# A change to a kernel

A Trainium2 kernel in raw Bass. Each change is traced through the code before it is run; then its result is given, and at the end why.

## The inputs

From the reference program:

~~~python
D_MODEL = 1024
BATCH = 1
SEQ = 512
DEPTH = 1
N_META = 16
ATT_HEADS = 4
ATT_HEAD_DIM = 64
ATT_V_DIM = 2 * ATT_HEAD_DIM
REC_HEADS = 4
REC_DK = 128
REC_DV = 128
ATT_WIDTH = ATT_HEADS * ATT_V_DIM
REC_WIDTH = REC_HEADS * REC_DV
MIX_WIDTH = ATT_WIDTH + REC_WIDTH
COL_SIZES = (
    ATT_HEADS * 2 * ATT_HEAD_DIM,
    ATT_HEADS * 2 * ATT_HEAD_DIM,
    ATT_WIDTH,
    REC_HEADS * REC_DK,
    REC_HEADS * REC_DK,
    REC_WIDTH,
    REC_WIDTH,
)
IN_COLS = sum(COL_SIZES)
SPLIT_POINTS = tuple(int(v) for v in np.cumsum(COL_SIZES)[:-1])
Q_BLOCK = 128
REC_CHUNK = 64
ROPE_THETA = 10000.0
PEER_HEADS = 8
PEER_QUERY_DIM = 256
N_KEYS = 128
N_EXPERTS = N_KEYS * N_KEYS
PEER_TOPK = 16
PEER_BLOCK = 128
EPS = 1e-6
EXPAND = 2
D_MIX = EXPAND * D_MODEL
D_SSD = D_MIX // 2
D_MLA = D_MIX - D_SSD
SSD_HEAD_DIM = 64
SSD_HEADS = D_SSD // SSD_HEAD_DIM
SSD_GROUPS = 2
SSD_HPG = SSD_HEADS // SSD_GROUPS
SSD_STATE = 128
CONV_WIDTH = 4
CHUNK = 128
MLA_HEADS = 8
D_FF = 2816
def setup_inputs(seed=0):
    out = dict(first_inputs(seed))
    for name, value in second_inputs(seed + 1).items():
        if name != "x":
            out[name + "_2"] = value
    return out
def setup_inputs(seed=0):
    import zlib
    import numpy as np
    out = dict(_drawn_inputs(seed))
    spreads = {}
    factors = {'rec_norm_w': 3.631,
     'diff_lambda_k2': 6.195,
     'diff_subln_w': 2.832,
     'final_norm_w': 2.75,
     'norm_ffn1_2': 2.745,
     'conv_b_2': 7.426,
     'd_skip_2': 28.158,
     'ssd_norm_w_2': 9.423,
     'q_norm_w_2': 8.0,
     'kv_norm_w_2': 3.312,
     'mla_norm_w_2': 9.015,
     'norm_ffn2_2': 3.38}
    for name, (base, spread) in spreads.items():
        noise = np.random.default_rng([zlib.crc32(name.encode()), seed]).standard_normal(out[name].shape)
        drawn = base * np.exp(spread * noise) if base else spread * noise
        out[name] = __import__('jax').numpy.asarray(drawn.astype(out[name].dtype))
    for name, factor in factors.items():
        out[name] = (out[name] * factor).astype(out[name].dtype)
    return out
~~~

## The kernel

This version passes the check below. Parts that the changes do not touch are left out, as marked.

~~~python
import math
from contextlib import ExitStack
import concourse.bass as bass
import numpy as np
from concourse import mybir
F32 = mybir.dt.float32
F32R = mybir.dt.float32r
U32 = mybir.dt.uint32
I32 = mybir.dt.int32
ALU = mybir.AluOpType
ACT = mybir.ActivationFunctionType
AX = mybir.AxisListType
P = 128
D = 1024
KC = D // P
T = 512
TT = T // P
# ... lines 18 to 20 left out
BANK = 512
EPS = 1e-6
NEG = -3.0e38
LOWEST = -3.4e38
AH, AHD, AV = 4, 64, 128
RH, RK = 4, 128
SUB = 16
LAM0 = 0.2
PH, TOPK, NK = 8, 16, 128
# ... lines 30 to 32 left out
SH, SHD, SG, SN = 16, 64, 2, 128
HPG = SH // SG
MH, NOPE, ROPE, MV = 8, 64, 32, 128
QKD = NOPE + ROPE
QL, KVL = 384, 256
class Chain:
    def __init__(self, engine, semaphore, start):
        self.engine, self.semaphore, self.count, self.base = engine, semaphore, start, 0
    def link(self, instruction):
        self.count += 1
        instruction.then_inc(self.semaphore, 1)
        self.engine.wait_ge(self.semaphore, self.base + self.count)
class Core:
    def __init__(self, nc, ctx):
        self.nc, self.ctx, self.steps, self.sems = nc, ctx, {}, {}
    def sem(self, name):
        if name not in self.sems:
            self.sems[name] = [self.nc.alloc_semaphore(name=numbered(name)), 0]
        return self.sems[name][0]
# ... lines 52 to 60 left out
class Signal:
    def __init__(self, core, name):
        self.core, self.name, self.handle = core, name, core.sem(name)
        self.base = core.sems[name][1]
    def at(self, n):
        return self.base + n
    def used(self, n):
        self.core.sems[self.name][1] = self.base + n
NAMES = {}
LIMIT = 229344
# ... lines 71 to 73 left out
def sbuf(nc, ctx, name, shape, dtype=F32):
    return ctx.enter_context(nc.sbuf_tensor(numbered(name), shape, dtype))
class Scratch:
    def __init__(self, nc, offset, end=None):
        self.nc, self.offset, self.end = nc, offset, end
    def sbuf(self, name, shape, dtype=F32):
        made = self.nc.alloc_sbuf_tensor_at(numbered(name), shape, dtype, offset=self.offset)
        self.offset += math.prod(shape[1:]) * 4 + 31 & ~31
        assert self.end is None or self.offset <= self.end, (name, self.offset, self.end)
        return made
def psum(nc, ctx, name, shape):
    return ctx.enter_context(nc.psum_tensor(numbered(name), shape, F32))
class Parts:
    def __init__(self, core, ctx, name, shape, scratch=None):
        def own(part):
            return sbuf(core.nc, ctx, part, shape, F32R) if scratch is None else scratch.sbuf(part, shape, F32R)
        self.high = own(f"{name}_high")
        self.low = own(f"{name}_low")
# ... lines 92 to 95 left out
def norm_to_features(core, x, ident, feat, scale, bias=None, meta=None, rstd_out=None, scratch=None, ahead=None):
    nc = core.nc
    first = NM if meta is not None else 0
# ... lines 99 to 102 left out
        sq = own("norm_sq", [P, 2, D])
        ss = own("norm_ss", [P, TT + 1])
        rstd = own("norm_rstd", [P, TT + 1])
        diag = own("norm_diag", [P, TT + 1, P])
        full = own("norm_full", [P, 4, T])
        banks = [psum(nc, ctx, f"norm_bank{i}", [P, BANK]) for i in range(7)]
        mbank = psum(nc, ctx, "norm_meta", [P, KC * NM])
        ss_clear, sq_done, sq_dve, ms_ready, rstd_ready, diag_ready, turned, whole, high, low = [
            Signal(core, f"norm_{n}") for n in ("ss_clear", "sq_done", "sq_dve", "ms_ready", "rstd_ready", "diag_ready",
                                                "turned", "whole", "high", "low")]
# ... lines 113 to 269 left out
    def __init__(self, source, wide, ranges, outs, k0=0, width=P):
        self.source, self.wide, self.ranges, self.outs = source, wide, ranges, outs
        self.k0, self.width = k0, width
def feature_slab(source, b, ranges, first):
    return Slab(source[b], False, ranges, list(range(first, first + len(ranges))))
def token_slabs(source, ranges, first, width=BANK):
    return [Slab(source[:, k:k + 2, :], True, ranges, list(range(first, first + len(ranges))), k, width)
            for k in range(0, KC, 2)]
class Weights:
    RAW = 3
    def __init__(self, core, ctx, name, slabs, rooms=None, ring=2):
        self.slabs, self.n, self.RING = slabs, len(slabs), ring
        if rooms is None:
            self.raw = sbuf(core.nc, ctx, f"{name}_raw", [P, self.RAW, D])
            self.w = Parts(core, ctx, f"{name}_w", [P, self.RING, D])
        else:
            self.raw = rooms[0].sbuf(f"{name}_raw", [P, self.RAW, D])
            self.w = Parts(core, ctx, f"{name}_w", [P, self.RING, D], rooms[1])
        self.arrived = [Signal(core, f"{name}_in{i}") for i in range(self.RAW)]
        self.high, self.low, self.used = [Signal(core, f"{name}_{n}") for n in ("high", "low", "used")]
        self.loaded = self.split = 0
# ... lines 291 to 295 left out
    def load(self, sp, n):
        slab, slot = self.slabs[n], n % self.RAW
        if n >= self.RAW:
            sp.wait_ge(self.low.handle, self.low.at(n - self.RAW + 1))
        dst = self.view(self.raw, slot, slab) if slab.wide else self.raw[:, slot, :]
        sp.dma_start(dst, slab.source).then_inc(self.arrived[slot].handle, 16)
    def split_high(self, act, n):
        ring, size = self.arrived[n % self.RAW], self.taken(self.slabs[n])
# ... lines 304 to 309 left out
        size = self.taken(self.slabs[n])
# ... lines 311 to 313 left out
    def load_first(self, sp):
        for n in range(self.RAW):
            self.load(sp, n)
        self.loaded = self.RAW
    def high_first(self, act):
        for n in range(self.RING):
            self.split_high(act, n)
    def low_first(self, dve):
        for n in range(self.RING):
            self.split_low(dve, n)
        self.split = self.RING
# ... lines 325 to 334 left out
def project(core, feat, weights, moves, beside=None, beside_dve=None, before_moves=None, beside_act=None, beside_pe=None,
            banks_used=8):
    nc = core.nc
    BANKS = banks_used
    slabs = weights.slabs
# ... lines 340 to 342 left out
        out_done, moved = [Signal(core, f"proj_{n}") for n in ("out_done", "moved")]
        low, used, taken = weights.low, weights.used, weights.taken
# ... lines 345 to 411 left out
    slabs, moves = [], []
# ... lines 413 to 427 left out
def projection_and_attention(core, t, dram, feat, weights, moves, gate_at, late_at):
    nc = core.nc
    ACH = 768
    PARTS = 9 * D // ACH
    N_ADA = PARTS * KC
    scale = AHD ** -0.5
# ... lines 434 to 436 left out
    slabs = weights.slabs
# ... lines 438 to 445 left out
    with ExitStack() as ctx:
# ... lines 447 to 462 left out
        turn_bank = psum(nc, ctx, "rot_bank", [P, 2, BANK])
# ... lines 464 to 472 left out
        out_done, moved = [core.sem(f"proj_{n}") for n in ("out_done", "moved")]
        mask_in = core.sem("mask_in")
        scored, max_ready, exp_done, weighed, turned, turned_moved, summed, out_moved = [
            core.sem(f"att_{n}") for n in ("scored", "max", "exp", "weighed", "turned", "turned_moved", "summed", "out_moved")]
        low, used = weights.low, weights.used
# ... lines 478 to 578 left out
            def sums(u):
                h, i = units[u]
                pe.wait_ge(turned_moved, 2 * u + 2)
                v = slice(h * AV, (h + 1) * AV)
                pe.matmul(out_bank, w_meta[:, u % 2, :], t.tm_meta[:, 0, v], start=True, stop=False)
                for j in range(i + 1):
                    last = pe.matmul(out_bank, w_turned[:, u % 2, j, :], t.tm[:, 0, j, v], start=False, stop=(j == i))
                last.then_inc(summed, 1)
# ... lines 587 to 607 left out
            def move(e):
                for dst, rows, cols in moves[e]:
                    last = act.activation(dst, bank_of(e)[rows, cols], ACT.Copy)
                last.then_inc(moved, 1)
# ... lines 612 to 660 left out
        def _(dve):
# ... lines 662 to 683 left out
            def maxima(u):
                for half in range(2):
# ... lines 686 to 688 left out
                    diag = parts[-1][0][:, parts[-1][2] - P:parts[-1][2]]
# ... lines 690 to 718 left out
            for u in range(N):
# ... lines 720 to 724 left out
                modulation(ADA_PLAIN + (N_ADA - ADA_PLAIN) * (u + 1) // N)
# ... lines 726 to 733 stand in the diff
    BR = 4
# ... lines 735 to 741 stand in the diff
        row_i = room.sbuf("row_i", [P, P], I32)
        col_i = room.sbuf("col_i", [P, P], I32)
# ... lines 744 to 761 stand in the diff
        l_done, l_moved, l_copied = [core.sem(f"gla_{n}") for n in ("l_done", "l_moved", "l_copied")]
        k_turned, k_moved, s_summed, s_ready, o_summed = [
            core.sem(f"scan_{n}") for n in ("k_turned", "k_moved", "s_summed", "s_ready", "o_summed")]
# ... lines 765 to 770 stand in the diff
            return slice(0, NM) if m == 0 else slice(NM + (m - 1) * P, NM + m * P)
        def size(m):
            return NM if m == 0 else P
        def values(m):
            return t.tm_meta[:, 1, :] if m == 0 else t.tm[:, 1, m - 1, :]
# ... lines 776 to 785 left out
        @block.sync
# ... lines 787 to 792 stand in the diff
            pool.iota(col_i[:, :], pattern=[[1, P]], base=0, channel_multiplier=0).then_inc(counted, 1)
# ... lines 794 to 797 left out
        def _(act):
            act.activation(k, k, ACT.Sigmoid).then_inc(sigmoids, 1)
            act.activation(q, q, ACT.Silu).then_inc(sigmoids, 1)
            act.activation(t.rg[:, 0:2, :], t.rg[:, 0:2, :], ACT.Silu).then_inc(gates, 1)
            for i in range(2):
                act.activation(sq[:, i * BANK:(i + 1) * BANK], t.mixed[:, i, :], ACT.Square).then_inc(squared, 1)
            def move_gate(u):
                act.wait_ge(gates_done, u + 1)
                act.activation(t.gate[:, u // 2, (u % 2) * BANK:(u % 2 + 1) * BANK], side[1 + u % 2][:, :], ACT.Copy,
                               scale=GATES[u // 2][1]).then_inc(gates_moved, 1)
            def kept(lv, n):
# ... lines 809 to 812 left out
                for at in range(0, P, 2 * b):
                    last = act.activation(pairs[at:at + b, n, :, at + b:at + 2 * b],
                                          l_bank[n % BR][at:at + b, :, at + b:at + 2 * b], ACT.Copy)
                last.then_inc(l_copied, 1)
            def move_keys(m):
# ... lines 818 to 824 stand in the diff
                act.wait_ge(folded, 2 * (LV - 2) + c + 1)
                act.activation(halves(kd[:, :, lo - NM:hi - NM], P // 2, True), halves(k[:, :, lo:hi], P // 2, True), ACT.Copy)\
# ... lines 827 to 830 left out
            act.activation(ss[:, :, 0:4], ss[:, :, 0:4], ACT.Sqrt).then_inc(rstd_ready, 1)
# ... lines 832 to 847 left out
            for n in range(2):
                act.wait_ge(o_summed, n + 1)
                act.activation(t.rec[:, n, :], o_bank[n], ACT.Copy)
                act.activation(sq[:, n * BANK:(n + 1) * BANK], o_bank[n], ACT.Square).then_inc(squared, 1)
# ... lines 852 to 854 left out
            act.activation(ss[:, :, 4:8], ss[:, :, 4:8], ACT.Sqrt).then_inc(rstd_ready, 1)
            act.wait_ge(o_summed, 4)
            act.activation(t.rec[:, 3, :], o_bank[3], ACT.Copy)
            for g in range(4):
                act.wait_ge(turned, g + 1)
# ... lines 860 to 865 stand in the diff
            dve.memset(ones[:, :], 1.0).then_inc(ones_ready, 1)
            dve.wait_ge(counted, 2)
            dve.tensor_tensor(apart_i[:, :], row_i[:, :], col_i[:, :], ALU.bitwise_xor).then_inc(told_apart, 1)
            def mean_squares(part):
# ... lines 870 to 873 left out
                dve.reciprocal(own, own).then_inc(ms_ready, 1)
# ... lines 875 to 910 left out
            def next_gain(j):
                own = gain[j][:, :, 1:] if j == 4 else gain[j]
                two = own.rearrange("p h (m w) -> p h m w", w=2)
# ... lines 914 to 966 left out
            dve.wait_ge(gates, 1)
# ... lines 968 to 970 left out
            for u in range(4):
# ... lines 972 to 978 stand in the diff
                if u >= 2:
                    pe.wait_ge(gates_moved, u - 1)
                col = GATES[u // 2][0] * D + (u % 2) * BANK
                pe.matmul(side[1 + u % 2][:, :], ones[:, :], t.ada_acc[:, col:col + BANK], start=True, stop=True)\
                    .then_inc(gates_done, 1)
            def turn_keys(m):
# ... lines 985 to 989 left out
                if m in (1, 3):
                    pe.wait_ge(k_moved, 1 if m == 1 else 2)
                src = k if m == 0 else kd
                at = span(0) if m == 0 else slice((m - 1) * P, m * P)
                for h in range(RH):
                    last = pe.transpose(side[int(m == 2)][0:size(m), h * RK:(h + 1) * RK], src[:, h, at], t.ident[:, :])
                last.then_inc(k_turned, 1)
            def state_sums(m):
                pe.wait_ge(k_moved, m + 1)
                if m in (1, 3):
# ... lines 1000 to 1006 stand in the diff
                g = lv * TT + n
# ... lines 1008 to 1067 left out
            for u in range(4):
                i, c = u // 2, u % 2
                for f in range(KC):
# ... lines 1071 to 1079 stand in the diff
    END = 54
    with ExitStack() as ctx:
        feat = room.sbuf("mixed_t", [P, KC, W])
        ss = room.sbuf("head_ss", [P, 2, KC])
        banks = [psum(nc, ctx, f"merge_bank{i}", [P, BANK]) for i in range(4)]
        squared, sums, ms_ready, rstd_ready, gates, scaled, turned, moved, out_done = [
# ... lines 1086 to 1094 left out
        def _(act):
# ... lines 1096 to 1108 left out
            for g in range(4):
                act.wait_ge(turned.handle, turned.at(g + 1))
                for f in (2 * g, 2 * g + 1):
                    act.activation(feat[:, f, :], banks[g][:, (f % 2) * W:(f % 2 + 1) * W], ACT.Copy,
                                   scale=t.mixed_scale[:, f:f + 1]).then_inc(moved.handle, 1)
# ... lines 1114 to 1149 left out
        def _(pe):
# ... lines 1151 to 1162 left out
            for u in range(4):
                i, c = u // 2, u % 2
                for k in range(KC):
                    last = pe.matmul(banks[u][:, :], feat[:, k, i * P:(i + 1) * P], w_out[:, c, k, :],
                                     start=(k == 0), stop=(k == KC - 1))
                    if k == KC - 1:
                        last.then_inc(out_done.handle, 1)
                    beside.sums(pe, 18 + 8 * u + k + 1)
            beside.sums(pe, END)
        for s, n in ((squared, 4), (sums, 2), (ms_ready, 1), (rstd_ready, 1), (gates, 1),
# ... lines 1173 to 1207 stand in the diff
    first = 2 * half
    with ExitStack() as ctx:
        sq = room.sbuf("peer_sq", [P, 2, D])
        ss = room.sbuf("peer_ss", [P, 2])
        diag = room.sbuf("peer_diag", [P, 2, P])
        full = room.sbuf("peer_full", [P, 2, 2, W])
        banks = [psum(nc, ctx, f"peer_bank{i}", [P, 2, W]) for i in range(4)]
        row_in, sq_act, sq_dve, ms_ready, rstd_ready, diag_ready, turned, whole, high, low = [
            Signal(core, f"peer_{n}") for n in ("row_in", "sq_act", "sq_dve", "ms_ready", "rstd_ready", "diag_ready2", "turned",
                                                "whole", "high", "low")]
        block = ctx.enter_context(nc.Block(no_gpsimd_drain=True))
        @block.sync
        def _(sp):
# ... lines 1221 to 1228 stand in the diff
        @block.scalar
        def _(act):
            act.activation(sq[:, 0, :], t.x[:, first, :], ACT.Square, accum_out=ss[:, 0:1]).then_inc(sq_act.handle, 1)
            beside.weights(act, 3)
            act.wait_ge(ms_ready.handle, ms_ready.at(1))
            act.activation(ss[:, :], ss[:, :], ACT.Sqrt).then_inc(rstd_ready.handle, 1)
            beside.weights(act, 8)
            for g in range(4):
                act.wait_ge(whole.handle, whole.at(g + 1))
                act.activation(feat.high[:, 2 * g:2 * g + 2, :], full[:, g % 2, :, :], ACT.Copy).then_inc(high.handle, 1)
                beside.weights(act, 9 + 2 * g)
            beside.weights(act, END)
# ... lines 1241 to 1248 stand in the diff
            dve.wait_ge(sq_act.handle, sq_act.at(1))
            dve.wait_ge(sq_dve.handle, sq_dve.at(1))
            chain.link(dve.tensor_scalar(ss[:, :], ss[:, :], 1.0 / D, EPS, ALU.mult, ALU.add))
            dve.reciprocal(ss[:, :], ss[:, :]).then_inc(ms_ready.handle, 1)
# ... lines 1253 to 1256 left out
            last.then_inc(diag_ready.handle, 1)
# ... lines 1258 to 1262 left out
            for g in range(5):
                if g < 4:
# ... lines 1265 to 1270 left out
                    last.then_inc(whole.handle, 1)
                if g >= 1:
                    two = slice(2 * g - 2, 2 * g)
                    dve.wait_ge(high.handle, high.at(g))
                    dve.tensor_tensor(feat.low[:, two, :], full[:, (g - 1) % 2, :, :], feat.high[:, two, :].bitcast(F32),
# ... lines 1276 to 1283 stand in the diff
            pe.wait_ge(diag_ready.handle, diag_ready.at(1))
            for g in range(4):
                for f in (2 * g, 2 * g + 1):
                    for i in range(2):
                        last = pe.matmul(banks[g][:, f % 2, i * P:(i + 1) * P], t.x[:, first + i, f * P:(f + 1) * P],
# ... lines 1289 to 1296 stand in the diff
            s.used(n)
        beside.advance(END)
def peer_scores(core, t, dram, half, feat, weights, keys, keys_in, query, scores, beside, experts):
    nc = core.nc
    W = 2 * P
    QB, RING, PACE = 2 * PH, weights.RING, 7
    END = PACE * QB + 8
    with ExitStack() as ctx:
# ... lines 1305 to 1307 left out
        low, q_done = weights.low, weights.used
        block = ctx.enter_context(nc.Block(no_gpsimd_drain=True))
        @block.sync
        def _(sp):
            if half == 0:
                experts.load(sp, dram)
            for b in range(weights.loaded, QB):
                weights.load(sp, b)
        @block.gpsimd
        def _(pool):
# ... lines 1318 to 1324 stand in the diff
                if b >= 3:
                    act.wait_ge(s_done.handle, s_done.at(b - 2))
                act.activation(query[:, b % 3, :], q_bank[b % 2][:, 0:W], ACT.Copy).then_inc(q_moved.handle, 1)
                if b + RING < QB:
                    weights.split_high(act, b + RING)
                if half == 0 and b == 9:
                    experts.exponentials(act, 0)
# ... lines 1332 to 1338 stand in the diff
                    weights.split_low(dve, b + RING)
                if half == 0 and b >= 5:
# ... lines 1341 to 1344 left out
                dve.tensor_copy(scores[:, at:at + 2 * PH + 1:2 * PH, :], s_bank[b % 2][:, 0:2, :]).then_inc(s_moved.handle, 1)
# ... lines 1346 to 1378 left out
class Alone:
    def gathers(self, pool, k):
        pass
    def dots(self, dve, k):
        pass
    def weights(self, act, k):
        pass
    def sums(self, pe, k):
        pass
    def advance(self, k):
        pass
class Experts:
    RING, UNITS, AHEAD = 6, TT * PH, 2
    SETS = AHEAD + 1
# ... lines 1393 to 1399 stand in the diff
        self.rows = room.sbuf("rows", [P, self.RING, 2 * D])
        self.rows_end = room.offset
        self.hid = room.sbuf("hid", [P, 3, self.RING])
        self.diag = room.sbuf("diag", [P, self.RING, P])
        self.step16 = room.sbuf("step16", [P, TOPK])
        self.s_rest = room.sbuf("s_rest", [P, 2, NK])
        self.top = room.sbuf("top", [P, 2, TOPK])
# ... lines 1407 to 1415 left out
        self.key = room.sbuf("key", [P, 2, TOPK])
# ... lines 1417 to 1423 stand in the diff
            core.sem(f"route_{n}") for n in ("routed", "logits", "exped", "gated")]
        self.dotted, self.diag_ready, self.slot_free, self.added = [
            core.sem(f"slot_{n}") for n in ("dotted", "diag_ready", "free", "added")]
# ... lines 1427 to 1429 left out
    def bank(self, tile):
# ... lines 1431 to 1433 left out
    def load(self, sp, dram):
        sp.dma_start(self.step16[:, :], dram["step16"]).then_inc(self.step_in, 16)
# ... lines 1436 to 1447 left out
    def dots(self, dve, k):
        while self.n_dve < self.upto(k, self.LEAD_DVE):
# ... lines 1450 to 1454 left out
            dve.tensor_tensor_reduce(out=self.rows[:, b, 0:D], in0=self.rows[:, b, 0:D], in1=self.hidden[:, tile, :],
                                     scale=1.0, scalar=0.0, op0=ALU.mult, op1=ALU.add,
                                     accum_out=self.hid[:, 0, b:b + 1]).then_inc(self.dotted, 1)
# ... lines 1458 to 1466 left out
        chain = self.core.chain(act, "act_step")
# ... lines 1468 to 1488 left out
    def sums(self, pe, k):
        while self.n_pe < self.upto(k, 0):
            n = self.n_pe
            b, tile = n % self.RING, n // SLOTS
            pe.wait_ge(self.diag_ready, n + 1)
            if n % SLOTS == 0 and tile >= 2:
                pe.wait_ge(self.added, 1 if tile == 2 else 3)
            for c in range(2):
                last = pe.matmul(self.y[self.bank(tile)][:, c * BANK:(c + 1) * BANK], self.diag[:, b, :],
                                 self.rows[:, b, D + c * BANK:D + (c + 1) * BANK],
                                 start=(n % SLOTS == 0), stop=(n % SLOTS == SLOTS - 1))
            last.then_inc(self.slot_free, 1)
            self.n_pe += 1
# ... lines 1502 to 1504 left out
        self.chain = self.core.chain(dve, "dve_step")
# ... lines 1506 to 1511 left out
    def route_unit(self, unit):
        top, top_i, top_f, best, best_i, soft = self.top, self.top_i, self.top_f, self.best, self.best_i, self.soft
        part_i, part_f, hit, key, cand = self.part_i, self.part_f, self.hit, self.key, self.cand
        SETS, AHEAD = self.SETS, self.AHEAD
# ... lines 1516 to 1541 left out
        flat = cand[:, :, :].rearrange("p a b -> p (a b)")
# ... lines 1543 to 1585 left out
def experts_and_feed_forward(core, t, dram, e, feat, rooms, scale_gate, w_gate, w_up, w_down, next_pieces):
    nc = core.nc
    W = 2 * P
# ... lines 1589 to 1593 left out
    RAW, RING = 3, 2
# ... lines 1595 to 1602 left out
    squares = rooms[0].sbuf("tile_sq", [P, D])
    ss = rooms[0].sbuf("tile_ss", [P, 2])
    turn = rooms[0].sbuf("tile_diag", [P, P])
    full = rooms[0].sbuf("tile_full", [P, 2, 4, P])
# ... lines 1607 to 1615 left out
        last_in, sums, means, roots, normed, turn_ready, turned, whole, high, featured = [
            core.sem(f"tile_{n}") for n in ("last_in", "sums", "means", "roots", "normed", "turn_ready", "turned", "whole",
                                            "high", "featured")]
        w_in = [core.sem(f"early_in{i}") for i in range(RAW)]
        w_high, w_low, used, silu_done, act_full, act_high, act_done, summed, scaled, added = [
            core.sem(f"early_{n}") for n in ("high", "low", "used", "silu", "full", "act_high", "act_done", "summed", "scaled",
                                             "added")]
# ... lines 1623 to 1822 left out
    def __init__(self, block, banks, feat, pieces, ready, turn):
        self.block, self.banks, self.feat, self.pieces, self.ready, self.turn = block, banks, feat, pieces, ready, turn
def mixer_out(core, t, ctx, dram, m, a, act_t, weights, gate, scale, shift, feat, pieces, gap, room, head_room):
    nc = core.nc
    n_blocks, low, used = weights.n, weights.low, weights.used
# ... lines 1828 to 1830 left out
    sq = room.sbuf("out_sq", [P, 2, BANK])
    ss = gap.sbuf("out_ss", [P, 2, TT])
    rstd = gap.sbuf("out_rstd", [P, TT])
    diag = gap.sbuf("out_diag", [P, TT, P])
    full = room.sbuf("out_full", [P, 4, T])
    banks = [psum(nc, ctx, f"out_bank{u}", [P, BANK]) for u in range(2 * TT)]
    summed, scaled, added, squared, means, roots, diags, turned, whole, high, low_done = [
        Signal(core, f"out_{n}") for n in ("summed", "scaled", "added", "squared", "means", "roots", "diags", "turned",
                                           "whole", "high", "low")]
# ... lines 1840 to 1935 left out
        for n, (first, end) in enumerate(groups):
# ... lines 1937 to 1949 left out
        chain = core.chain(dve, "dve_step")
# ... lines 1951 to 1971 left out
        for n, (first, end) in enumerate(groups):
# ... lines 1973 to 2006 left out
    def __init__(self, core, ctx, sources, raw=None):
        self.sources, self.n = sources, len(sources)
        if raw is None:
            self.raw = sbuf(core.nc, ctx, "piece_raw", [P, self.RING, D])
            self.place(core, ctx)
        else:
            self.raw = raw
        self.arrived = [Signal(core, f"piece_in{i}") for i in range(self.RING)]
        self.high_done, self.low_done, self.used = [Signal(core, f"piece_{n}") for n in ("high", "low", "used")]
    def place(self, core, ctx, scratch=None):
        self.w = Parts(core, ctx, "piece_w", [P, self.RING, D], scratch)
    def load(self, sp, p):
        if p >= self.RING:
            sp.wait_ge(self.low_done.handle, self.low_done.at(p - self.RING + 1))
        sp.dma_start(self.raw[:, p % self.RING, :], self.sources[p]).then_inc(self.arrived[p % self.RING].handle, 16)
# ... lines 2022 to 2032 left out
    def load_first(self, sp):
        for p in range(self.RING):
            self.load(sp, p)
    def high_first(self, act):
        for p in range(self.RING):
            self.high(act, p)
    def low_first(self, dve):
        for p in range(self.RING):
            self.low(dve, p)
# ... lines 2042 to 2052 left out
    def __init__(self, core, t, room, w_dram, out):
        self.t, self.w_dram = t, w_dram
        self.w = room.sbuf("rows_w", [P, D])
        self.sq = room.sbuf("rows_sq", [P, 2, BANK])
        self.ss = room.sbuf("rows_ss", [P, 2, TT])
        self.rstd = room.sbuf("rows_rstd", [P, TT])
        self.w_in, self.squared, self.means, self.roots, self.done, self.stored = [
            core.sem(f"rows_{n}") for n in ("w_in", "squared", "means", "roots", "done", "stored")]
        self.chain = lambda dve: core.chain(dve, "dve_step")
        self.rows = out.rearrange("o (t p) d -> p (o t) d", p=P)
    def load(self, sp):
        sp.dma_start(self.w[:, :], self.w_dram.broadcast_to([P, D])).then_inc(self.w_in, 16)
# ... lines 2065 to 2094 left out
def swiglu(core, t, gate, feat=None, first=0, pieces=None, joined=None, room=None, rows=None):
    nc = core.nc
    tiles = range(first, TT)
    W, UNITS = len(tiles) * P, 2 * len(tiles)
# ... lines 2099 to 2439 left out
        def move(act, b):
            act.wait_ge(turned, b + 1)
            src = bank[b % 2][:, :].rearrange("p (c s) -> p c s", c=TT)
            dst = m.x_tok[:, :, b * P:(b + 1) * P] if b < XB else m.b_tok[:, :, b - XB, :]
            act.activation(dst, src, ACT.Copy).then_inc(moved_act, 1)
# ... lines 2445 to 2670 left out
def mla_attention(core, t, dram, m, a, ahead):
# ... lines 2672 to 2675 left out
    SR = 3
    with ExitStack() as ctx:
# ... lines 2678 to 2680 left out
        H = D // SG
# ... lines 2682 to 2712 left out
            def values(u):
                h, i = units[u]
                pe.wait_ge(turned_moved, u + 1)
                if u >= 2:
                    pe.wait_ge(out_moved, u - 1)
                for j in range(i + 1):
                    last = pe.matmul(out_bank[u % 2][:, :], p_turned[:, u % 2, j, :], a.v[:, j, h * MV:(h + 1) * MV],
                                     start=(j == 0), stop=(j == i))
                last.then_inc(summed, 1)
# ... lines 2722 to 2868 left out
def build(nc, dram, out):
    NAMES.clear()
    with ExitStack() as ctx:
# ... lines 2872 to 2881 left out
        with ExitStack() as first:
# ... lines 2883 to 2898 left out
            mixed_at = nc.sbuf_base
            t.mixed = sbuf(nc, first, "mixed", [P, TT, BANK])
            with ExitStack() as proj:
                token_feat = Parts(core, proj, "feat", [P, KC, NT])
                slabs, moves = first_slabs(t, dram)
# ... lines 2904 to 2909 left out
            behind = nc.sbuf_base
# ... lines 2911 to 2949 stand in the diff
            pieces = Pieces(core, ctx, feed_forward_pieces(*ffn1),
                            Scratch(nc, hidden_at - 16 * D, hidden_at).sbuf("piece_raw", [P, Pieces.RING, D]))
# ... lines 2952 to 3046 left out
~~~

## The check

Each version is built for the chip and then run in the instruction-level simulator with its race detector on. The run must end, and the outputs must be finite and agree with the reference within bounds. A version can fail by a data race, a semaphore race, a deadlock, NaN or inf, wrong values, a read of memory that it has not written, or a refusal by the build. The simulator fills memory that was never written with NaN and refuses most reads of bytes that still belong to an earlier tile. The race detector takes semaphore waits and drains, with what follows from them, as order. Queue order serves between TensorE's matmuls and transposes, except in the row-tile case below; on another engine it does not order a compute instruction's write after an earlier compute instruction's read, whatever the distance. It also counts as data races, when nothing orders them, two engines on one PSUM bank and 32-partition quadrant, reads included; two matmuls from different row tiles of one tiling mode into one bank and quadrant; and two Pool instructions in which different Q7 cores both read or both write the same 16 partitions, the cores being counted from each operand's start partition. A wait on an engine's compute instruction covers its earlier compute instructions. Most reads of SBUF or PSUM bytes last written under another tensor's name are refused, padding included.

## Change 1, to the kernel above

~~~diff
--- before.py
+++ after.py
@@ -726,8 +726,9 @@
                 maxima(u)
             weigh(N - 1)
         weights.close()
-def scan_and_merge(core, t, dram, w_out, room, sq):
+def scan_merge_features(core, t, dram, w_out, y, room, tall, flat, spare, sq, feat_parts, hidden, row_w, weights, keys, keys_in):
     nc = core.nc
+    PARTS = ((0, 1), (3, 4), (6, 7))
     GATES = ((2, 0.5), (5, 1.0), (8, 0.5))
     Q, K = 2 * AH, 2 * AH + RH
     LV, OPEN = 7, 5
@@ -735,7 +736,7 @@
     W, W2 = RH * RK, 2 * P
     CHUNK = T // 2
     with ExitStack() as ctx:
-        qe = room.sbuf("qe", [P, RH, T])
+        qe = tall.sbuf("qe", [P, RH, T])
         gain = [t.fm[:, AH:2 * AH, :]]
         for j in range(1, LV + 1):
             gain.append(room.sbuf(f"gain{2 ** j}", [P, RH, (NT if j <= 4 else T) // 2 ** j])[:, :, :])
@@ -744,18 +745,27 @@
         apart_i = room.sbuf("apart_i", [P, P], I32)
         apart = room.sbuf("apart", [P, P])
         beyond = room.sbuf("beyond", [P, OPEN, P])
-        keys = room.sbuf("keys_t", [P, 2, W])
-        ones = room.sbuf("ones", [P, P])
-        ss = room.sbuf("head_ss", [P, 2, KC])
+        keys_t = flat.sbuf("keys_t", [P, 2, W])
+        ones = spare.sbuf("ones", [P, P])
+        norm_w = spare.sbuf("norm_w", [P, 3, KC])
+        ss = spare.sbuf("head_ss", [P, 2, KC])
+        behind = Scratch(nc, t.meta_at + 4 * D, None)
+        tile_sq = behind.sbuf("peer_sq", [P, 2, D])
+        tile_ss = spare.sbuf("peer_ss", [P, 2])
+        diag = behind.sbuf("peer_diag", [P, 2, P])
+        full = behind.sbuf("peer_full", [P, 2, 2, W2])
         kd = t.tm[:, 0, :, :]
         pairs = t.fm[:, 0:TT, 0:W].rearrange("p n (h s) -> p n h s", s=P)
         state = t.fm[:, TT:2 * TT, 0:W].rearrange("p m (h v) -> p m h v", v=RK)
         feat = qe[:, :, :].rearrange("p h (u n) -> p (h u) n", n=W2)
-        side = [psum(nc, ctx, f"side_bank{i}", [P, W]) for i in range(3)]
+        side = [y[0][:, 0:W], y[0][:, W:2 * W], y[1][:, 0:W]]
+        cols = y[1][:, W:W + 6 * KC].rearrange("p (m a f) -> p m a f", a=2, f=KC)
         l_bank = [psum(nc, ctx, f"l_bank{i}", [P, RH, P]) for i in range(BR)]
         o_bank = [bank[:, :, :].rearrange("p h s -> p (h s)") for bank in l_bank]
-        turn_bank = [side[0][:, :], side[1][:, :], side[2][:, :], o_bank[0]]
-        ones_ready, gates_done, gates_moved = [core.sem(f"mod_{n}") for n in ("ones", "gates", "gates_moved")]
+        turn_bank = [side[0], side[1], side[2], o_bank[0]]
+        peer_bank = [l_bank[(g + 1) % BR][:, :, :].rearrange("p (u c) s -> p u (c s)", u=2) for g in range(4)]
+        ones_ready, gates_done, gates_moved, norms_in, cols_done = [
+            core.sem(f"mod_{n}") for n in ("ones", "gates", "gates_moved", "norms_in", "cols")]
         counted, apart_ready, told_apart, sigmoids, keys_ready, queries_ready, folded, last_keys, last_copied, last_queries = [
             core.sem(f"gla_{n}") for n in ("counted", "apart_ready", "told_apart", "sigmoids", "keys_ready", "queries_ready",
                                            "folded", "last_keys", "last_copied", "last_queries")]
@@ -765,6 +775,10 @@
         w_loaded, squared, ms_ready, rstd_ready, gates, scaled, turned, moved, out_done = [
             core.sem(f"merge_{n}") for n in ("w_in", "squared", "ms", "rstd", "gates", "scaled", "turned", "moved",
                                              "out_done")]
+        x_added = core.sem("merge_x_added")
+        row_in, sq_act, sq_dve, tile_ms, tile_rstd, diag_ready, bank_turned, whole, high, low = [
+            core.sem(f"peer_{n}") for n in ("row_in", "sq_act", "sq_dve", "ms", "rstd", "diag_ready2", "turned", "whole",
+                                            "high", "low")]
         block = ctx.enter_context(nc.Block(no_gpsimd_drain=True))
         q, k = t.fm[:, Q:Q + RH, :], t.fm[:, K:K + RH, :]
         def span(m):
@@ -787,6 +801,13 @@
         def _(sp):
             for c in range(2):
                 sp.dma_start(w_out[:, c, :, :], dram["w_out_t"][c]).then_inc(w_loaded, 16)
+            sp.dma_start(norm_w[:, :, :], dram["norms_2"]).then_inc(norms_in, 16)
+            sp.wait_ge(gates_done, 2)
+            sp.dma_start(row_w[:, :], dram["ffn_norm_w"].broadcast_to([P, D])).then_inc(row_in, 16)
+            sp.wait_ge(s_ready, TT)
+            weights.load_first(sp)
+            sp.wait_ge(out_done, 4)
+            sp.dma_start(keys[:, :, :], dram["peer_subkeys"]).then_inc(keys_in.handle, 16)
         @block.gpsimd
         def _(pool):
             pool.iota(row_i[:, :], pattern=[[0, P]], base=0, channel_multiplier=1).then_inc(counted, 1)
@@ -818,7 +839,7 @@
                 act.wait_ge(k_turned, m + 1)
                 if m >= 2:
                     act.wait_ge(s_summed, m - 1)
-                act.activation(keys[0:size(m), m % 2, :], side[int(m == 2)][0:size(m), :], ACT.Copy).then_inc(k_moved, 1)
+                act.activation(keys_t[0:size(m), m % 2, :], side[int(m == 2)][0:size(m), :], ACT.Copy).then_inc(k_moved, 1)
             def last_halves(c):
                 tiles = slice(2 * c, min(2 * c + 2, TT - 1))
                 lo, hi = NM + tiles.start * P, NM + tiles.stop * P
@@ -860,6 +881,14 @@
                 for f in (2 * g, 2 * g + 1):
                     act.activation(feat[:, f, :], turn_bank[g][:, (f % 2) * W2:(f % 2 + 1) * W2], ACT.Copy,
                                    scale=t.mixed_scale[:, f:f + 1]).then_inc(moved, 1)
+            act.wait_ge(x_added, 2)
+            act.activation(tile_sq[:, 0, :], t.x[:, 0, :], ACT.Square, accum_out=tile_ss[:, 0:1]).then_inc(sq_act, 1)
+            act.wait_ge(tile_ms, 1)
+            act.activation(tile_ss[:, :], tile_ss[:, :], ACT.Sqrt).then_inc(tile_rstd, 1)
+            weights.high_first(act)
+            for g in range(4):
+                act.wait_ge(whole, g + 1)
+                act.activation(feat_parts.high[:, 2 * g:2 * g + 2, :], full[:, g % 2, :, :], ACT.Copy).then_inc(high, 1)
         @block.vector
         def _(dve):
             chain = core.chain(dve, "dve_step")
@@ -972,7 +1001,41 @@
                 tile, c = u // 2, u % 2
                 dve.wait_ge(out_done, u + 1)
                 x = t.x[:, tile, c * BANK:(c + 1) * BANK]
-                dve.tensor_tensor(x, x, turn_bank[u], ALU.add)
+                dve.tensor_tensor(x, x, turn_bank[u], ALU.add).then_inc(x_added, 1)
+            dve.wait_ge(x_added, 4)
+            dve.tensor_tensor_reduce(out=tile_sq[:, 1, :], in0=t.x[:, 1, :], in1=t.x[:, 1, :], scale=1.0,
+                                     scalar=0.0, op0=ALU.mult, op1=ALU.add, accum_out=tile_ss[:, 1:2]).then_inc(sq_dve, 1)
+            dve.wait_ge(sq_act, 1)
+            dve.wait_ge(sq_dve, 1)
+            chain.link(dve.tensor_scalar(tile_ss[:, :], tile_ss[:, :], 1.0 / D, EPS, ALU.mult, ALU.add))
+            dve.reciprocal(tile_ss[:, :], tile_ss[:, :]).then_inc(tile_ms, 1)
+            dve.wait_ge(tile_rstd, 1)
+            for i in range(2):
+                last = dve.tensor_scalar(diag[:, i, :], t.ident[:, :], tile_ss[:, i:i + 1], None, ALU.mult)
+            last.then_inc(diag_ready, 1)
+            dve.wait_ge(row_in, 16)
+            for i in range(2):
+                dve.scalar_tensor_tensor(hidden[:, i, :], t.x[:, i, :], tile_ss[:, i:i + 1], row_w[:, :], ALU.mult, ALU.mult)
+            weights.low_first(dve)
+            for g in range(5):
+                if g < 4:
+                    dve.wait_ge(bank_turned, g + 1)
+                    if g >= 2:
+                        dve.wait_ge(low, g - 1)
+                    for f in (2 * g, 2 * g + 1):
+                        last = dve.tensor_scalar(full[:, g % 2, f % 2, :], peer_bank[g][:, f % 2, :], t.ffn_norm[:, f:f + 1],
+                                                 None, ALU.mult)
+                    last.then_inc(whole, 1)
+                if g >= 1:
+                    two = slice(2 * g - 2, 2 * g)
+                    dve.wait_ge(high, g)
+                    dve.tensor_tensor(feat_parts.low[:, two, :], full[:, (g - 1) % 2, :, :],
+                                      feat_parts.high[:, two, :].bitcast(F32), ALU.subtract).then_inc(low, 1)
+            dve.wait_ge(norms_in, 16)
+            dve.wait_ge(cols_done, 1)
+            chain.link(dve.tensor_copy(t.shift[:, :, :], cols[:, :, 0, :]))
+            chain.link(dve.tensor_scalar(t.scale[:, :, :], cols[:, :, 1, :], 1.0, None, ALU.add))
+            chain.link(dve.tensor_tensor(t.scale[:, :, :], t.scale[:, :, :], norm_w[:, :, :], ALU.mult))
         @block.tensor
         def _(pe):
             def gate_row(u):
@@ -1000,7 +1063,7 @@
                     pe.wait_ge(s_ready, 1 if m == 1 else 2)
                 for h in range(RH):
                     w = slice(h * RK, (h + 1) * RK)
-                    last = pe.matmul(side[1 if m == 2 else 2][:, w], keys[0:size(m), m % 2, w], values(m)[:, w],
+                    last = pe.matmul(side[1 if m == 2 else 2][:, w], keys_t[0:size(m), m % 2, w], values(m)[:, w],
                                      start=True, stop=True)
                 last.then_inc(s_summed, 1)
             def level(lv, n):
@@ -1071,9 +1134,26 @@
                     last = pe.matmul(turn_bank[u], feat[:, f, i * P:(i + 1) * P], w_out[:, c, f, :],
                                      start=(f == 0), stop=(f == KC - 1))
                 last.then_inc(out_done, 1)
+            for part, pair_of in enumerate(PARTS):
+                for a, m in enumerate(pair_of):
+                    for f in range(KC):
+                        col = m * D + f * P
+                        last = pe.matmul(cols[:, part, a, f:f + 1], t.ada_acc[:, col:col + P], ones[:, 0:1],
+                                         start=True, stop=True)
+            last.then_inc(cols_done, 1)
+            pe.wait_ge(diag_ready, 1)
+            for g in range(4):
+                for f in (2 * g, 2 * g + 1):
+                    for i in range(2):
+                        last = pe.matmul(peer_bank[g][:, f % 2, i * P:(i + 1) * P], t.x[:, i, f * P:(f + 1) * P], diag[:, i, :],
+                                         start=True, stop=True)
+                last.then_inc(bank_turned, 1)
         for name, n in (("squared", 4), ("ms", 2), ("rstd", 2), ("gates", 1), ("scaled", 3), ("turned", 4), ("moved", KC),
                         ("out_done", 4)):
             Signal(core, f"merge_{name}").used(n)
+        for name, n in (("row_in", 16), ("sq_act", 1), ("sq_dve", 1), ("ms", 1), ("rstd", 1), ("diag_ready2", 1), ("turned", 4),
+                        ("whole", 4), ("high", 4), ("low", 4)):
+            Signal(core, f"peer_{name}").used(n)
 def first_merge(core, t, dram, w_out, half, room, sq, beside):
     nc = core.nc
     W = 2 * P
@@ -1173,35 +1253,7 @@
                      (scaled, 4), (turned, 4), (moved, KC), (out_done, 4)):
             s.used(n)
         beside.advance(END)
-class Modulation:
-    PARTS = ((0, 1), (3, 4), (6, 7))
-    def __init__(self, core, t, dram, room, bank):
-        self.t, self.norms = t, dram["norms_2"]
-        self.cols = bank[:, 0:6 * KC].rearrange("p (m a f) -> p m a f", a=2, f=KC)
-        self.ones = room.sbuf("mod_ones", [P, P])
-        self.norm_w = room.sbuf("norm_w", [P, 3, KC])
-        self.norms_in, self.ones_ready, self.done = [core.sem(f"mod_{n}") for n in ("norms_in", "ones", "cols")]
-    def load(self, sp):
-        sp.dma_start(self.norm_w[:, :, :], self.norms).then_inc(self.norms_in, 16)
-    def ones_set(self, dve):
-        dve.memset(self.ones[:, :], 1.0).then_inc(self.ones_ready, 1)
-    def sums(self, pe):
-        pe.wait_ge(self.ones_ready, 2)
-        for part, pair_of in enumerate(self.PARTS):
-            for a, m in enumerate(pair_of):
-                for f in range(KC):
-                    col = m * D + f * P
-                    last = pe.matmul(self.cols[:, part, a, f:f + 1], self.t.ada_acc[:, col:col + P], self.ones[:, 0:1],
-                                     start=True, stop=True)
-        last.then_inc(self.done, 1)
-    def move(self, dve, chain):
-        t = self.t
-        dve.wait_ge(self.norms_in, 16)
-        dve.wait_ge(self.done, 1)
-        chain.link(dve.tensor_copy(t.shift[:, :, :], self.cols[:, :, 0, :]))
-        chain.link(dve.tensor_scalar(t.scale[:, :, :], self.cols[:, :, 1, :], 1.0, None, ALU.add))
-        chain.link(dve.tensor_tensor(t.scale[:, :, :], t.scale[:, :, :], self.norm_w[:, :, :], ALU.mult))
-def peer_features(core, t, dram, half, feat, room, hidden, row_w, beside, weights, keys, keys_in, modulation=None):
+def peer_features(core, t, dram, half, feat, room, hidden, row_w, beside, weights, keys, keys_in):
     nc = core.nc
     W = 2 * P
     END = 18
@@ -1221,8 +1273,6 @@
             sp.dma_start(row_w[:, :], dram["ffn_norm_w"].broadcast_to([P, D])).then_inc(row_in.handle, 16)
             weights.load_first(sp)
             sp.dma_start(keys[:, :, :], dram["peer_subkeys"]).then_inc(keys_in.handle, 16)
-            if modulation is not None:
-                modulation.load(sp)
         @block.gpsimd
         def _(pool):
             beside.gathers(pool, END)
@@ -1241,8 +1291,6 @@
         @block.vector
         def _(dve):
             chain = core.chain(dve, "dve_step")
-            if modulation is not None:
-                modulation.ones_set(dve)
             dve.tensor_tensor_reduce(out=sq[:, 1, :], in0=t.x[:, first + 1, :], in1=t.x[:, first + 1, :], scale=1.0,
                                      scalar=0.0, op0=ALU.mult, op1=ALU.add, accum_out=ss[:, 1:2]).then_inc(sq_dve.handle, 1)
             beside.dots(dve, 2)
@@ -1276,8 +1324,6 @@
                                       ALU.subtract).then_inc(low.handle, 1)
                 beside.dots(dve, 9 + 2 * g)
             beside.dots(dve, END)
-            if modulation is not None:
-                modulation.move(dve, chain)
         @block.tensor
         def _(pe):
             beside.sums(pe, 6)
@@ -1289,8 +1335,6 @@
                                          diag[:, i, :], start=True, stop=True)
                 last.then_inc(turned.handle, 1)
                 beside.sums(pe, 7 + g)
-            if modulation is not None:
-                modulation.sums(pe)
             beside.sums(pe, END)
         for s, n in ((row_in, 16), (sq_act, 1), (sq_dve, 1), (ms_ready, 1), (rstd_ready, 1), (diag_ready, 1),
                      (turned, 4), (whole, 4), (high, 4), (low, 4)):
@@ -1318,7 +1362,8 @@
             beside.gathers(pool, END)
         @block.scalar
         def _(act):
-            weights.high_first(act)
+            if half == 1:
+                weights.high_first(act)
             for b in range(QB):
                 beside.weights(act, PACE * b + 8)
                 act.wait_ge(q_done.handle, q_done.at(b + 1))
@@ -1332,7 +1377,8 @@
             beside.weights(act, END)
         @block.vector
         def _(dve):
-            weights.low_first(dve)
+            if half == 1:
+                weights.low_first(dve)
             for b in range(QB):
                 beside.dots(dve, PACE * b + 9)
                 if b + RING < QB:
@@ -1393,7 +1439,7 @@
     LEAD_DVE, LEAD_ACT = 2, 1
     SLOTS_ALL = TT * SLOTS
     LOGIT_SLOT = 11
-    def __init__(self, core, ctx, t, hidden, scores, room):
+    def __init__(self, core, t, hidden, scores, room, y):
         self.core, self.t, self.hidden, self.scores = core, t, hidden, scores
         self.start = 0
         self.n_pool = self.n_dve = self.n_act = self.n_pe = 0
@@ -1417,7 +1463,7 @@
         self.experts = room.sbuf("experts", [P, self.SETS, TOPK], U32)
         self.gates = room.sbuf("gates", [P, self.SETS, TOPK])
         self.soft = room.sbuf("soft", [P, 3, TOPK])
-        self.y = [psum(core.nc, ctx, f"peer_y{i}", [P, D]) for i in range(2)]
+        self.y = y
         self.step_in = core.sem("step16_in")
         self.got = [core.sem(f"rows_in{i}") for i in range(self.RING)]
         self.routed, self.logits, self.exped, self.gated = [
@@ -2911,39 +2957,43 @@
             top = LIMIT - 8 * KC * T
             hidden_at = top - 4 * TT * D
             w_out = Scratch(nc, top, LIMIT).sbuf("w_out", [P, 2, KC, BANK])
-            scan_and_merge(core, t, dram, w_out, Scratch(nc, behind, top),
-                           Scratch(nc, t.meta_at, t.meta_at + 4 * D).sbuf("head_sq0", [P, D]))
             one = Scratch(nc, low, mixed_at)
             scores = one.sbuf("scores", [P, TT * 2 * PH, NK])
             rows_at = one.offset
-            e = Experts(core, first, t, Scratch(nc, hidden_at, top).sbuf("hidden", [P, TT, D]), scores, one)
+            merge_sq_at = hidden_at + 4 * (TT - 1) * D
+            y = [psum(nc, first, f"peer_y{i}", [P, D]) for i in range(2)]
+            e = Experts(core, t, Scratch(nc, hidden_at, top).sbuf("hidden", [P, TT, D]), scores, one, y)
             e.table = dram["peer_table"]
-            merge_sq_at = hidden_at + 4 * (TT - 1) * D
-            def half_of(half, beside):
-                if half == 1:
-                    first_merge(core, t, dram, w_out, half, Scratch(nc, behind, hidden_at),
-                                Scratch(nc, merge_sq_at, top).sbuf("head_sq", [P, D]), beside)
-                if half == 0:
-                    room = Scratch(nc, rows_at, e.rows_end)
-                    small = Scratch(nc, behind, hidden_at)
-                else:
-                    room = Scratch(nc, top, LIMIT)
-                    small = Scratch(nc, mixed_at, hidden_at)
-                half_feat = Parts(core, first, "half_feat", [P, KC, 2 * P], room)
-                row_w = (room if half == 0 else small).sbuf("ffn_norm_row", [P, D])
-                keys = small.sbuf("subkeys", [P, 2 * PH, NK])
-                query = small.sbuf("query", [P, 3, 2 * P])
-                slabs = [feature_slab(dram["peer_w_query"], b, [(0, 2 * P)], b) for b in range(2 * PH)]
-                raw_room = room if half == 0 else small
-                weights = Weights(core, first, "query", slabs, (raw_room, room))
-                norm_room = Scratch(nc, room.offset - 4 * 4 * D, room.end)
-                keys_in = Signal(core, "keys_in")
-                modulation = Modulation(core, t, dram, small, e.y[0]) if half == 0 else None
-                peer_features(core, t, dram, half, half_feat, norm_room, e.hidden, row_w, beside, weights, keys, keys_in,
-                              modulation)
-                peer_scores(core, t, dram, half, half_feat, weights, keys, keys_in, query, scores, beside, e)
-            half_of(0, Alone())
-            half_of(1, e)
+            keys_in = Signal(core, "keys_in")
+            def query_slabs():
+                return [feature_slab(dram["peer_w_query"], b, [(0, 2 * P)], b) for b in range(2 * PH)]
+            with ExitStack() as ctx_0:
+                half_feat = Parts(core, ctx_0, "half_feat0", [P, KC, 2 * P], Scratch(nc, rows_at - 8 * KC * 2 * P, rows_at))
+                row_w = Scratch(nc, low + 8 * D, low + 12 * D).sbuf("ffn_norm_row0", [P, D])
+                after = Scratch(nc, hidden_at + 8 * D, top)
+                keys = after.sbuf("subkeys0", [P, 2 * PH, NK])
+                query = Scratch(nc, mixed_at, mixed_at + 8 * BANK).sbuf("query0", [P, 3, 2 * P])
+                early = Scratch(nc, behind, hidden_at)
+                weights = Weights(core, ctx_0, "query", query_slabs(),
+                                  (early, Scratch(nc, e.rows_end - 16 * D, e.rows_end)))
+                scan_merge_features(core, t, dram, w_out, y, Scratch(nc, behind, hidden_at - 1024),
+                                    Scratch(nc, hidden_at + 8 * D, top), Scratch(nc, hidden_at, hidden_at + 8 * D),
+                                    Scratch(nc, hidden_at - 1024, hidden_at),
+                                    Scratch(nc, t.meta_at, t.meta_at + 4 * D).sbuf("head_sq0", [P, D]),
+                                    half_feat, e.hidden, row_w, weights, keys, keys_in)
+                peer_scores(core, t, dram, 0, half_feat, weights, keys, keys_in, query, scores, Alone(), e)
+            first_merge(core, t, dram, w_out, 1, Scratch(nc, behind, hidden_at),
+                        Scratch(nc, merge_sq_at, top).sbuf("head_sq", [P, D]), e)
+            room = Scratch(nc, top, LIMIT)
+            small = Scratch(nc, mixed_at, hidden_at)
+            half_feat = Parts(core, first, "half_feat", [P, KC, 2 * P], room)
+            row_w = small.sbuf("ffn_norm_row", [P, D])
+            keys = small.sbuf("subkeys", [P, 2 * PH, NK])
+            query = small.sbuf("query", [P, 3, 2 * P])
+            weights = Weights(core, first, "query", query_slabs(), (small, room))
+            norm_room = Scratch(nc, room.offset - 4 * 4 * D, room.end)
+            peer_features(core, t, dram, 1, half_feat, norm_room, e.hidden, row_w, e, weights, keys, keys_in)
+            peer_scores(core, t, dram, 1, half_feat, weights, keys, keys_in, query, scores, e, e)
             ffn1 = dram["ffn1_w_gate_2"], dram["ffn1_w_up_2"], dram["ffn1_w_down_2"][0]
             rooms = [Scratch(nc, mixed_at, hidden_at), Scratch(nc, low, low + 4 * TT * PH * NK),
                      Scratch(nc, hidden_at, hidden_at + 4 * 2 * D)]
~~~

### Trace

1. The diff, in order.
 - Signature: `scan_merge_features` takes `y, room, tall, flat, spare`, feature parts, `hidden`, `row_w`, `weights`, `keys`, `keys_in`, and gains `PARTS`.
 - Buffers: `qe` goes to `tall`, `keys_t` to `flat`, and `ones`, `norm_w`, `ss`, `tile_ss` to `spare`. `tile_sq`, `diag`, `full` start at `t.meta_at + 4 * D`.
 - PSUM: `side` becomes three banks of `y`, `cols` the fourth, and `peer_bank` views `l_bank`.
 - Semaphores: `norms_in`, `cols_done`, `x_added` and ten `peer_` names.
 - SP: loads of `norm_w`, `row_w`, three raw slabs and `keys`.
 - ACT, DVE and PE tails: the half 0 norm, transposes and modulation columns.
 - `Modulation` is removed; `peer_features` loses its argument; `peer_scores` does its first splits only for half 1.
 - `Experts` receives `y`. `build` opens half 0 with new addresses and makes one `keys_in` before both halves.

2. PSUM. Two `y` tensors of [128, 1024] F32 take four banks and `l_bank` takes four, so eight. `cols` occupies columns 512 to 559 of `y[1]`, and `side[2]` only 0 to 511. DVE reads `cols` after `dve.wait_ge(cols_done, 1)`. Could a transpose meet a reader? `peer_bank[0..3]` are `l_bank[1], [2], [3], [0]`. `l_bank[0]` is also `turn_bank[3]`, read by DVE at u=3. PE reaches the transposes past `pe.wait_ge(diag_ready, 1)`, and DVE reaches that increment after `dve.wait_ge(x_added, 4)`. Each g has its own bank, so PE at g+1 does not touch what DVE reads at g. Closed.

3. `spare` in bytes: `ones` 512, `norm_w` 96, `ss` 64, `tile_ss` 8 rounded to 32, total 704 of 1024. `tall` holds 4·512·4 = 8192 of 8192, and `flat` holds 4096 of 8192. `room` holds gains 4224+2112+1056+544+256+128+64 = 8384 (528 rounded to 544), four [P, P] buffers 2048, and `beyond` 2560, total 12992. The passing half 1 puts 4096+8192+3072+12288 = 27648 in `Scratch(nc, mixed_at, hidden_at)`. `mixed` itself is 8192, which leaves 19456 if `behind` directly follows it. That exceeds 12992+1024. Space closes under that reading.

4. Does `row_w` overwrite live modulation data? It sits at `low + 8 * D` to `low + 12 * D`. The old code read the `PARTS` chunks of `t.ada_acc` in half 0's `peer_features` while everything from `rows_at` was overwritten, which suits `ada_acc` starting at `low`, though its allocation is left out. Chunk 2 is then exactly those bytes. SP waits `gates_done, 2`, and u=0,1 both read chunk `GATES[0][0]` = 2. `PARTS` omits chunk 2. `half_feat0` is 16384 bytes ending at `rows_at`, hence chunks 4 to 7. ACT writes its high part after `whole`, which follows `bank_turned`. The column matmuls and gate rows 5 and 8 are earlier on PE, and a wait on an engine's compute instruction covers its earlier compute instructions. Closed under that placement.

5. Tail trips. x tile 0 is complete at `x_added` 2, which ACT awaits. DVE awaits 4 before squaring tile 1. `sq_act` 1, `sq_dve` 1, then the chained `tensor_scalar`, `tile_ms`, ACT Sqrt, `tile_rstd`, two diagonals, `diag_ready`. g=0 writes `full[:, 0]`, g=1 writes `full[:, 1]`, g=2 waits `low` 1 before slot 0 again, g=3 waits `low` 2, and g=4 only finishes the last low part. ACT runs `high_first` before waiting `whole` 1, and its data comes from SP after `s_ready`, which waits for nothing in this tail. No cycle appears.

6. Hidden and keys. `hidden[:, 0:2]` covers `flat`, whose `keys_t` was last read by PE well before `out_done` 4. `subkeys0` covers `qe`, whose last readers are the output matmuls, and SP waits `out_done, 4`. `query0` needs 3·256·4 = 3072 bytes from `mixed_at`. Tiles 2 and 3 of `t.mixed`, needed by half 1, start at +4096. These close.

7. Raw slabs: 12288 bytes from `behind` cover the gains, `apart` and part of `beyond`, and SP waits only `s_ready, TT`. Are any of these read after the fourth state? The DVE fold and mask lines are left out, so this stays open. The placements of `t.meta_at + 4 * D` and of the split weights likewise rest on left-out allocations.

8. Semaphore bases of the fused part. It waits raw values 1, 4 and 16 on `peer_` names at first use. The epilogue calls `used` on each. Half 1 builds fresh Signals inside `peer_features`, so `row_in` is awaited from base 16. "ms" and "rstd" differ from "ms_ready" and "rstd_ready", so those start at 0 in half 1. Consistent. `ones_ready` now gets one increment, and the removed block held the wait for 2.

9. Split counters. `load_first` sets `loaded` to 3 and `low_first` sets `split`. `peer_scores` at half 0 skips both first splits and continues from `weights.loaded`. Half 1 still performs them. Consistent.

10. `keys_in`. The old code ran `keys_in = Signal(core, "keys_in")` inside `half_of`, so once per half. The new code runs it once, before both. `Signal.__init__` freezes `self.base = core.sems[name][1]`, and `used` changes only `core.sems[self.name][1]`, never `self.base`. So this object has base 0 in both halves and `keys_in.at(16)` is 16 in both. Half 0's DMA brings the semaphore to 16. Half 1's DMA in `peer_features`, `.then_inc(keys_in.handle, 16)`, takes it to 32. A half 1 wait on `at(16)` is already met before that DMA lands.

11. Does something else order half 1's `subkeys` write before the PE reads? The weight slabs arrive on other semaphores and were issued earlier on SP. The Trainium skill's page "DMA: Bandwidth & Descriptors" says only the full completion count shows that the data has landed, and that completion is not FIFO per issuing engine. No printed instruction in half 1 waits for 32. The wait inside `peer_scores` is left out. If it uses `at(16)`, as the printed `at` waits and the old per-half recreation suggest, the read is unordered with the DMA. A literal such as 16·(half+1) would escape this.

12. Weighing. The stale `keys_in` base ranks first. It holds on every schedule if the left-out wait follows the `at` pattern, because the frozen base is printed. In that case the score matmuls of half 1 read `subkeys` while its DMA is unordered, which the detector would name a data race. The raw slabs over gains and masks in step 7 are met earlier in the run but are only possible, and would give the same kind of failure. The forecast is a data race, with doubt because the wait itself is not printed.

Verdict before the run: it fails with a data race (chance of passing: 35 in 100).

### Result

The version failed with a data race.

~~~text
RaceCondition: Single-core race (core 0)
READ(subkeys_5894) without proper synchronization with prior op WRITE(subkeys_5894) that updates keys_in to 32, but this READ only waited on keys_in >= 16. The prior op is SDMA packets on HWDGE queue of SP (qSPDynamicHW) engines 0,1,2,3,4,5,6,7,8,9,10,11,12,13,14,15 (#68 on engine 0).
Prior Instruction I-5910 :  SP DMACopy out=[dt.float32@subkeys_5894_set:[[2048, 128], [1, 2048]]] in=[dt.float32@in_peer_subkeys_set:[[2048, 128], [1, 2048]]] queue=qSPDynamicHW mode=Copy oob_is_err=True cce_op=AluOpType.bypass single_packet=False ant_dge_precooked=True  update:S[keys_in]+=16
Current Instruction I-8461 :  PE Matmult wait:S[query_moved]>=17 out=[dt.float32@score_bank0_2_set:[[512, 128], [1, 128]]] in=[dt.float32@subkeys_5894_set:[[2048, 128], [1, 128]], dt.float32@query_5895_set:[[768, 128], [1, 128]]] start_tensor_calc=True stop_tensor_calc=True tile_size=(128, 128) tile_position=(0, 0) 
~~~

## Trying a fix

Steps 10 and 11 found this fault: the DMA into `subkeys_5894` raises `keys_in` to 32, while the PE matmul's read is covered only by `keys_in >= 16`. Half 1 needs a `Signal` made after half 0's use is booked, likely in left-out lines of `peer_scores`.

~~~diff
--- before.py
+++ after.py
@@ -2993,4 +2993,5 @@
             weights = Weights(core, first, "query", query_slabs(), (small, room))
             norm_room = Scratch(nc, room.offset - 4 * 4 * D, room.end)
+            keys_in = Signal(core, "keys_in")
             peer_features(core, t, dram, 1, half_feat, norm_room, e.hidden, row_w, e, weights, keys, keys_in)
             peer_scores(core, t, dram, 1, half_feat, weights, keys, keys_in, query, scores, e, e)
~~~

If half 0 books its 16 as the old per-half objects required, the new `Signal` takes base 16 and `at(16)` becomes 32, the full count of half 1's DMA. No space, bank or instruction is added. `Weights` is already rebuilt for half 1. The reported read comes late, in half 1's scores, so the fused part likely stands; a race or wrong value hidden behind it remains the main risk. Chance of passing: 80 in 100.

The patched version passed the check.

The run confirms that a fresh base before half 1 cures the race. It adds no order beyond the wait for half 1's own keys, and the fused part of the change stays whole. That half 0 books its 16 was inferred from left-out lines, and the pass bears it out. No other printed object that half 1 waits on is shared in this way. The patched version was not run on a chip.

## Why change 1 failed

The rule that decides the case is that a `Signal` keeps the base of its construction: `used` changes only the core's count. It comes from the printed `Signal` class. Before the change, `half_of` made the object anew in each call, so half 1 took its base after half 0's count.

A chip has the same hazard. By the completion rule that step 11 cites, half 1's score matmuls may read whatever lay in `subkeys` before. How often that would happen is not known; much work separates the two instructions.

The trace in hindsight. The forecast was right. Step 10 decided it, by the frozen base.

Step 7, "SP waits only `s_ready, TT`", is false: `sp.wait_ge(gates_done, 2)` also precedes the raw loads.

Step 11, "The weight slabs ... were issued earlier on SP", is false for most: `load_first` issues 3 of the 16 before the keys, and `peer_scores` issues the other 13 after them.

Steps 10 to 12 rested on the left-out wait, whose value the message gives. Steps 4 and 7 rested on left-out allocations and DVE lines. The raw slabs over gains and masks, named as a possible second fault, stand unchanged in the patched version, so the check finds no race there.

To carry over. When a per-half helper is unrolled and an object that records a semaphore base at construction is hoisted out of it, recompute each later wait from the frozen base and compare it with the count to which the awaited instruction brings the semaphore.
